# Gated hybrid layer: block attention, spatial gating, projections and residual

A Trainium2 kernel in Tile, and a series of changes to it. Each change is traced through the code, then its result is given.

The kernel walks a list `G` of 120 weight slabs, each [128, 2048], which the sync queue loads into four `raw` slots; ScalarE and VectorE split every slab, or blocks and block sums of it, into a high and a low float32r half two entries ahead of its matmuls. Each product with a slab is formed from three matmuls into PSUM banks, and the quad entries after `q` with `kp` in `SK` use a seven-product block scheme whose partial results `early` and `final` combine. The `q` quad runs on the unnormalised input and is scaled by `rstd` afterwards, while the normalised halves are prepared meanwhile. Attention, spatial gating and transposes are queued with `at` and run after chosen entries, on `big` and `unit` slots. Tile derives the semaphores and slot waits, and `manual_schedule` keeps the Activation and DVE order as written until entry 8.

## The reference

~~~python
import jax, jax.numpy as jnp
from jax import lax
import numpy as np
D_MODEL = 2048
BATCH = 1
SEQ = 256
DEPTH = 1
N_ATT_HEADS = 8
HEAD_DIM = 128
ATT_WIDTH = N_ATT_HEADS * HEAD_DIM
MOBA_BLOCK = 256
MOBA_TOPK = 3
Q_CHUNK = 128
N_SGU_GROUPS = 8
SGU_GROUP_DIM = 128
SGU_WIDTH = N_SGU_GROUPS * SGU_GROUP_DIM
SGU_CHUNK = 128
IN_SPLITS = (ATT_WIDTH, ATT_WIDTH, ATT_WIDTH, ATT_WIDTH,
             SGU_WIDTH, SGU_WIDTH, SGU_WIDTH,
             D_MODEL, D_MODEL)
IN_WIDTH = 4 * ATT_WIDTH + 3 * SGU_WIDTH + 2 * D_MODEL
EPS = 1e-6
NEG_INF = -1e30
kernel_name = "hybrid_moba_gmlp_gated_layer"
def rms_norm(x, g):
    xf = x.astype(jnp.float32)
    y = xf * lax.rsqrt(jnp.mean(xf * xf, axis=-1, keepdims=True) + EPS)
    return (y * g.astype(jnp.float32)).astype(x.dtype)
def moba_attention(q, k, v):
    B, S, H, Dh = q.shape
    nb = -(-S // MOBA_BLOCK)
    s_pad = nb * MOBA_BLOCK
    topk = min(MOBA_TOPK, nb)
    nc = S // Q_CHUNK
    scale = Dh ** -0.5
    qh = q.transpose(0, 2, 1, 3)
    pad = ((0, 0), (0, 0), (0, s_pad - S), (0, 0))
    kh = jnp.pad(k.transpose(0, 2, 1, 3), pad)
    vh = jnp.pad(v.transpose(0, 2, 1, 3), pad)
    k_blocks = kh.reshape(B, H, nb, MOBA_BLOCK, Dh)
    v_blocks = vh.reshape(B, H, nb, MOBA_BLOCK, Dh)
    k_mean = jnp.mean(k_blocks.astype(jnp.float32), axis=3)
    q_chunks = qh.reshape(B, H, nc, Q_CHUNK, Dh).transpose(2, 0, 1, 3, 4)
    bi = jnp.arange(B)[:, None, None, None]
    hi = jnp.arange(H)[None, :, None, None]
    blk_ids = jnp.arange(nb)
    def one_chunk(args):
        qc, c = args
        q_pos = c * Q_CHUNK + jnp.arange(Q_CHUNK)
        cur = (c * Q_CHUNK) // MOBA_BLOCK
        gate = jnp.einsum('bhqd,bhnd->bhqn', qc.astype(jnp.float32), k_mean)
        gate = jnp.where(blk_ids < cur, gate, NEG_INF)
        _, idx = lax.top_k(gate, topk)
        valid = idx < cur
        k_sel = k_blocks[bi, hi, idx]
        v_sel = v_blocks[bi, hi, idx]
        s_past = jnp.einsum('bhqd,bhqknd->bhqkn', qc, k_sel,
                            preferred_element_type=jnp.float32) * scale
        s_past = jnp.where(valid[..., None], s_past, NEG_INF)
        k_own = lax.dynamic_index_in_dim(k_blocks, cur, axis=2, keepdims=False)
        v_own = lax.dynamic_index_in_dim(v_blocks, cur, axis=2, keepdims=False)
        s_own = jnp.einsum('bhqd,bhnd->bhqn', qc, k_own,
                           preferred_element_type=jnp.float32) * scale
        key_pos = cur * MOBA_BLOCK + jnp.arange(MOBA_BLOCK)
        s_own = jnp.where(key_pos[None, :] <= q_pos[:, None], s_own, NEG_INF)
        logits = jnp.concatenate(
            [s_past.reshape(B, H, Q_CHUNK, topk * MOBA_BLOCK), s_own], axis=-1)
        p = jax.nn.softmax(logits, axis=-1)
        p_past = p[..., :topk * MOBA_BLOCK].reshape(B, H, Q_CHUNK, topk, MOBA_BLOCK)
        p_own = p[..., topk * MOBA_BLOCK:]
        o = (jnp.einsum('bhqkn,bhqknd->bhqd', p_past.astype(v_sel.dtype), v_sel)
             + jnp.einsum('bhqn,bhnd->bhqd', p_own.astype(v_own.dtype), v_own))
        return o.astype(qc.dtype)
    out = lax.map(one_chunk, (q_chunks, jnp.arange(nc, dtype=jnp.int32)))
    return out.transpose(1, 0, 3, 2, 4).reshape(B, S, H * Dh)
def spatial_gating(u, v, v_norm_g, w_s, b_s):
    B, S, _ = u.shape
    n = S // SGU_CHUNK
    vg = rms_norm(v.reshape(B, S, N_SGU_GROUPS, SGU_GROUP_DIM), v_norm_g)
    vg = vg.reshape(B, n, SGU_CHUNK, N_SGU_GROUPS, SGU_GROUP_DIM)
    causal = jnp.tril(jnp.ones((SGU_CHUNK, SGU_CHUNK), dtype=bool))
    w = jnp.where(causal[None], w_s, jnp.zeros((), w_s.dtype))
    mixed = jnp.einsum('gts,bnsgc->bntgc', w, vg) + b_s.T[:, :, None]
    return u * mixed.reshape(B, S, SGU_WIDTH)
def hybrid_layer(x, norm_g, w_in, q_norm_g, k_norm_g, sgu_norm_g, w_s, b_s,
                 w_proj_a, w_proj_b, w_out):
    B, S, _ = x.shape
    h = rms_norm(x, norm_g)
    proj = h @ w_in
    cuts = [int(c) for c in np.cumsum(IN_SPLITS)[:-1]]
    q, k, v, z_a, u_b, v_b, z_b, g_a, g_b = jnp.split(proj, cuts, axis=-1)
    q = rms_norm(q.reshape(B, S, N_ATT_HEADS, HEAD_DIM), q_norm_g)
    k = rms_norm(k.reshape(B, S, N_ATT_HEADS, HEAD_DIM), k_norm_g)
    v = v.reshape(B, S, N_ATT_HEADS, HEAD_DIM)
    att = moba_attention(q, k, v)
    y_a = (att * jax.nn.silu(z_a)) @ w_proj_a
    sgu = spatial_gating(jax.nn.gelu(u_b), jax.nn.gelu(v_b), sgu_norm_g, w_s, b_s)
    y_b = (sgu * jax.nn.silu(z_b)) @ w_proj_b
    merged = jax.nn.sigmoid(g_a) * y_a + jax.nn.sigmoid(g_b) * y_b
    return x + merged @ w_out
def setup_inputs(seed: int = 0) -> dict:
    key = jax.random.key(seed)
    ks = jax.random.split(key, 12)
    f32 = jnp.float32
    x = jax.random.normal(ks[0], (BATCH, SEQ, D_MODEL), f32)
    norm_g = 1.0 + 0.02 * jax.random.normal(ks[1], (DEPTH, D_MODEL), f32)
    w_in = jax.random.normal(ks[2], (DEPTH, D_MODEL, IN_WIDTH), f32) * D_MODEL ** -0.5
    q_norm_g = 1.0 + 0.02 * jax.random.normal(ks[3], (DEPTH, HEAD_DIM), f32)
    k_norm_g = 1.0 + 0.02 * jax.random.normal(ks[4], (DEPTH, HEAD_DIM), f32)
    sgu_norm_g = 1.0 + 0.02 * jax.random.normal(ks[5], (DEPTH, SGU_GROUP_DIM), f32)
    w_spatial = jax.random.normal(ks[6], (DEPTH, N_SGU_GROUPS, SGU_CHUNK, SGU_CHUNK), f32) * SGU_CHUNK ** -0.5
    b_spatial = 1.0 + 0.1 * jax.random.normal(ks[7], (DEPTH, N_SGU_GROUPS, SGU_CHUNK), f32)
    w_proj_a = jax.random.normal(ks[8], (DEPTH, ATT_WIDTH, D_MODEL), f32) * ATT_WIDTH ** -0.5
    w_proj_b = jax.random.normal(ks[9], (DEPTH, SGU_WIDTH, D_MODEL), f32) * SGU_WIDTH ** -0.5
    w_out = jax.random.normal(ks[10], (DEPTH, D_MODEL, D_MODEL), f32) * D_MODEL ** -0.5
    return {"x": x, "norm_g": norm_g, "w_in": w_in, "q_norm_g": q_norm_g,
            "k_norm_g": k_norm_g, "sgu_norm_g": sgu_norm_g, "w_spatial": w_spatial,
            "b_spatial": b_spatial, "w_proj_a": w_proj_a, "w_proj_b": w_proj_b,
            "w_out": w_out}
def reference(x, norm_g, w_in, q_norm_g, k_norm_g, sgu_norm_g, w_spatial, b_spatial,
              w_proj_a, w_proj_b, w_out):
    for l in range(DEPTH):
        x = hybrid_layer(x, norm_g[l], w_in[l], q_norm_g[l], k_norm_g[l], sgu_norm_g[l],
                         w_spatial[l], b_spatial[l], w_proj_a[l], w_proj_b[l], w_out[l])
    return x
_drawn_inputs = setup_inputs
def setup_inputs(seed=0):
    import zlib
    import numpy as np
    out = dict(_drawn_inputs(seed))
    spreads = {}
    factors = {'norm_g': 6.342, 'q_norm_g': 8.0, 'k_norm_g': 8.0, 'sgu_norm_g': 8.0, 'b_spatial': 2.845}
    for name, (base, spread) in spreads.items():
        noise = np.random.default_rng([zlib.crc32(name.encode()), seed]).standard_normal(out[name].shape)
        drawn = base * np.exp(spread * noise) if base else spread * noise
        out[name] = __import__('jax').numpy.asarray(drawn.astype(out[name].dtype))
    for name, factor in factors.items():
        out[name] = (out[name] * factor).astype(out[name].dtype)
    return out
~~~

## The kernel

This version passes the check below.

~~~python
from contextlib import ExitStack
import numpy as np
import concourse.bacc as bacc
import concourse.bass as bass
import concourse.tile as tile
from concourse import mybir
from concourse.bass_utils import run_bass_kernel_spmd
from concourse.masks import make_identity
from concourse._compat import with_exitstack
F32 = mybir.dt.float32
F32R = mybir.dt.float32r
BF16 = mybir.dt.bfloat16
U8 = mybir.dt.uint8
AF = mybir.ActivationFunctionType
ALU = mybir.AluOpType
AX = mybir.AxisListType
P = 128
S = 256
D = 2048
KT = D // P
H = 8
EPS = 1e-6
NEG_INF = -1e30
ATT_SCALE = P ** -0.5
WORDS = 2048
B = 512
COLS = {"q": 0, "k": 1024, "v": 2048, "za": 3072, "ub": 4096, "vb": 5120, "zb": 6144,
        "ga": 7168, "gb": 9216}
SK = (0, 1, 2, 3)
MIXED = (4, 5, 0, 1, 6, 2, 3, 7)
PLAIN = (0, 1, 2, 3, 4, 5, 6, 7)
NVEC = KT + 2 + H
def schedule():
    s = []
    def quad(name, c, order):
        s.extend(("quad", name, c, kp, n) for n, kp in enumerate(order))
    quad("q", 0, PLAIN)
    for name in ("k", "v", "za", "vb", "ub", "zb"):
        quad(name, 0, MIXED)
    for c in range(4):
        quad("g", c, MIXED)
        s.extend(("proj", "proj", c, q, q) for q in range(4))
    for c in range(4):
        s.extend(("out", "out", c, q, q) for q in range(4))
    return s
@with_exitstack
def hybrid_layer_kernel(
    ctx: ExitStack,
    tc: tile.TileContext,
    w: bass.AP,
    xT: bass.AP,
    x: bass.AP,
    wsT: bass.AP,
    sg: bass.AP,
    out: bass.AP,
):
    nc = tc.nc
    G = schedule()
    NG = len(G)
    const = ctx.enter_context(tc.tile_pool(name="const", bufs=1))
    big = ctx.enter_context(tc.tile_pool(name="big", bufs=10))
    unit = ctx.enter_context(tc.tile_pool(name="unit", bufs=10))
    wpool = ctx.enter_context(tc.tile_pool(name="wpool", bufs=6))
    small = ctx.enter_context(tc.tile_pool(name="small", bufs=4))
    psum = ctx.enter_context(tc.tile_pool(name="psum", bufs=1, space=bass.MemoryType.PSUM))
    def slot(dtype, name):
        return big.tile([P, WORDS], dtype, tag="big", name=name)
    def u(name, dtype=F32):
        return unit.tile([P, B], dtype, tag="u", name=name)
    def bank(b, name):
        return psum.tile([P, B], F32, tag=f"b{b}", name=name)
    def f(ap):
        return ap.bitcast(F32)
    raw, wh, wl, th, tl = {}, {}, {}, {}, {}
    def strassen(i):
        return i < NG and G[i][0] == "quad" and G[i][1] != G[0][1] and G[i][3] in SK
    def load_piece(i, a, b):
        nc.sync.dma_start(raw[i][:, a:b], w[i, :, a:b])
    def new_raw(i):
        raw[i] = wpool.tile([P, WORDS], F32, tag="raw", bufs=4, name=f"raw{i}")
    def load(i, pieces=1):
        if i >= NG:
            return
        new_raw(i)
        n = WORDS // pieces
        for a in range(pieces):
            load_piece(i, a * n, (a + 1) * n)
    def halve(h, l, r):
        nc.scalar.copy(h, r)
        nc.vector.tensor_tensor(l, r, f(h), op=ALU.subtract)
    def split(i, pieces=1, js=None):
        if i >= NG:
            return
        r = raw[i]
        if not strassen(i):
            if i not in wh:
                wh[i] = wpool.tile([P, WORDS], F32R, tag="wh", bufs=3, name=f"wh{i}")
                wl[i] = wpool.tile([P, WORDS], F32R, tag="wl", bufs=3, name=f"wl{i}")
            n = WORDS // pieces
            for j in js or range(pieces):
                sl = slice(j * n, (j + 1) * n)
                halve(wh[i][:, sl], wl[i][:, sl], r[:, sl])
            return
        t = wpool.tile([P, WORDS], F32, tag="raw", bufs=4, name=f"t{i}")
        two = t[:, 0:2 * B].rearrange("p (a n) -> p a n", a=2)
        nc.vector.tensor_tensor(two, r[:, B:3 * B].rearrange("p (a n) -> p a n", a=2),
                                r[:, None, 0:B].to_broadcast([P, 2, B]), op=ALU.add)
        nc.vector.tensor_tensor(t[:, 2 * B:3 * B], t[:, 0:B], r[:, 2 * B:3 * B], op=ALU.add)
        nc.vector.tensor_tensor(t[:, 3 * B:], t[:, 2 * B:3 * B], r[:, 3 * B:], op=ALU.add)
        wh[i] = wpool.tile([P, 3 * B], F32R, tag="whp", bufs=2, name=f"whp{i}")
        wl[i] = wpool.tile([P, 3 * B], F32R, tag="wlp", bufs=2, name=f"wlp{i}")
        halve(wh[i], wl[i], r[:, B:])
        th[i] = wpool.tile([P, WORDS], F32R, tag="wh", bufs=3, name=f"th{i}")
        tl[i] = wpool.tile([P, WORDS], F32R, tag="wl", bufs=3, name=f"tl{i}")
        halve(th[i], tl[i], t)
    X = {}
    def heads(ap):
        return ap.rearrange("p (h d) -> p h d", d=P)
    xv = const.tile([P, NVEC + S], F32, name="xv")
    vec = xv[:, 0:NVEC]
    xt = [slot(F32, f"xt{i}").rearrange("p (k t) -> p k t", t=S) for i in range(2)]
    xu_h, xu_l = [], []
    def load_x(p0, p1):
        nc.sync.dma_start(xt[p0 // 8][:, p0 % 8:(p1 - 1) % 8 + 1, :],
                          xT[:, NVEC + p0 * S:NVEC + p1 * S].rearrange("p (k t) -> p k t", t=S))
    new_raw(0)
    nc.sync.dma_start(xv, xT[:, 0:NVEC + S])
    load_piece(0, 0, B)
    load_piece(0, B, 2 * B)
    load_x(1, 2)
    load_piece(0, 2 * B, WORDS)
    load_x(2, 4)
    load(1, pieces=2)
    load_x(4, 8)
    load(2, pieces=2)
    load_x(8, 12)
    load(3)
    load_x(12, 16)
    xn = [slot(F32, f"xnat{m}") for m in range(2)]
    for m in range(2):
        nc.sync.dma_start(xn[m], x[m * P:(m + 1) * P, :])
    for i in range(2):
        xu_h.append(slot(F32R, f"xuh{i}").rearrange("p (k t) -> p k t", t=S))
        xu_l.append(slot(F32R, f"xul{i}").rearrange("p (k t) -> p k t", t=S))
    warm = unit.tile([P, B], BF16, tag="u", name="warm")
    nc.vector.memset(warm, 0.0)
    ps_w = bank(0, "ps_w")
    for _ in range(8):
        nc.tensor.matmul(ps_w, warm[:, 0:P], warm, start=True, stop=True)
    def split_x(kp, js=None):
        i, a = kp // 4, 2 * (kp % 4)
        for j in js or range(2):
            src = xv[:, NVEC:] if kp + j == 0 else xt[i][:, a + j, :]
            nc.scalar.activation(xt[i][:, a + j, :], src, AF.Copy, scale=vec[:, 2 * kp + j:2 * kp + j + 1])
        sl = slice(a + js[0], a + js[0] + 1) if js else slice(a, a + 2)
        src = xt[i][:, sl, :]
        nc.scalar.copy(xu_h[i][:, sl, :], src)
        nc.vector.tensor_tensor(xu_l[i][:, sl, :], src, f(xu_h[i][:, sl, :]), op=ALU.subtract)
    ident = const.tile([P, P], F32, name="ident")
    make_identity(nc, ident)
    mhalf = const.tile([P, 8], F32, name="mhalf")
    nc.gpsimd.memset(mhalf, -0.5)
    tri_f = u("tri_f").rearrange("p (h t) -> p h t", t=P)
    nc.gpsimd.memset(tri_f, 1.0)
    nc.gpsimd.affine_select(out=tri_f, in_=tri_f, pattern=[[0, 4], [-1, P]], base=0,
                            channel_multiplier=1, compare_op=ALU.is_ge, fill=0.0)
    tri = const.tile([P, 4, P], U8, name="tri")
    nc.gpsimd.tensor_copy(tri, tri_f)
    gain = const.tile([P, P], F32, name="gain")
    def load_mix():
        X["ws"] = [u(f"ws{c}") for c in range(2)]
        for c in range(2):
            t = heads(X["ws"][c])
            nc.sync.dma_start(t, wsT[:, 4 * c:4 * c + 4, :])
            nc.gpsimd.affine_select(out=t, in_=t, pattern=[[0, 4], [1, P]], base=0,
                                    channel_multiplier=-1, compare_op=ALU.is_ge, fill=0.0)
        nc.sync.dma_start(gain, bass.AP(tensor=sg.tensor, offset=sg.offset, ap=[[0, P], [1, P]]))
    rstd = const.tile([P, 2], F32, name="rstd")
    R = xv[:, NVEC:]
    ssum = const.tile([P, 2], F32, name="ssum")
    def rsqrt(dst, src, n, count):
        ms = small.tile([P, 8], F32, tag="ms", name="ms")
        nc.vector.tensor_scalar(ms[:, :n], src, 1.0 / count, EPS, op0=ALU.mult, op1=ALU.add)
        nc.gpsimd.tensor_tensor(dst, ms[:, :n], mhalf[:, :n], op=ALU.pow)
    def stats():
        for m in range(2):
            nc.scalar.activation(xn[m], xn[m], AF.Square, accum_out=ssum[:, m:m + 1])
        rsqrt(rstd, ssum, 2, D)
    def stats_row():
        ps = bank(0, "ps_R")
        for m in range(2):
            nc.tensor.transpose(ps[:, m * P:(m + 1) * P], rstd[:, m:m + 1].to_broadcast([P, P]), ident)
        nc.scalar.copy(R, ps[:, 0:S])
    xh, xl = [None, None], [None, None]
    Fs, Fh, Fl = None, None, None
    def normalise(i):
        src = xt[i]
        nc.vector.tensor_tensor(src, src, R[:, None, :].to_broadcast([P, 8, S]), op=ALU.mult)
    def halves_x(i):
        xh[i] = slot(F32R, f"xh{i}").rearrange("p (k t) -> p k t", t=S)
        xl[i] = slot(F32R, f"xl{i}").rearrange("p (k t) -> p k t", t=S)
        nc.scalar.copy(xh[i], xt[i])
        nc.vector.tensor_tensor(xl[i], xt[i], f(xh[i]), op=ALU.subtract)
    def forms():
        nonlocal Fs
        Fs = slot(F32, "F").rearrange("p (a k t) -> p a k t", a=4, t=P)
        X = xt[0].rearrange("p (k h) t -> p k h t", h=2)
        a11, a12, a21, a22 = X[:, :, 0, 0:P], X[:, :, 1, 0:P], X[:, :, 0, P:], X[:, :, 1, P:]
        F = [Fs[:, a] for a in range(4)]
        nc.vector.tensor_tensor(F[0], a22, a21, op=ALU.subtract)
        nc.vector.scalar_tensor_tensor(F[1], F[0], -1.0, a11, op0=ALU.mult, op1=ALU.subtract)
        nc.vector.tensor_tensor(F[2], a11, a21, op=ALU.subtract)
        nc.vector.tensor_tensor(F[3], a12, F[1], op=ALU.add)
    def halves_f():
        nonlocal Fh, Fl
        Fh = slot(F32R, "Fh").rearrange("p (a k t) -> p a k t", a=4, t=P)
        Fl = slot(F32R, "Fl").rearrange("p (a k t) -> p a k t", a=4, t=P)
        nc.scalar.copy(Fh, Fs)
        nc.vector.tensor_tensor(Fl, Fs, f(Fh), op=ALU.subtract)
    def three(acc, hi, lo, bh, bl, start, stop, first=False):
        order = ((lo, bh), (hi, bh), (hi, bl))
        if first:
            order = ((hi, bh), (lo, bh), (hi, bl))
        for n, (a, b) in enumerate(order):
            nc.tensor.matmul(acc, a, b, start=(start and n == 0), stop=(stop and n == 2))
    BLK = {"12": 0, "11": 1, "22": 2, "21": 3}
    def direct(L, hs, ls, i, kp, start, stop):
        t, a = kp // 4, 2 * (kp % 4)
        order = [(c, kh) for c in range(4) for kh in range(2)]
        if i == 0:
            order = [(c, kh) for kh in range(2) for col in (1, 0) for c in (col, 2 + col)]
        for c, kh in order:
            r, col = c // 2, c % 2
            hi = hs[t][:, a + kh, r * P:(r + 1) * P]
            lo = ls[t][:, a + kh, r * P:(r + 1) * P]
            o = BLK[f"{kh + 1}{col + 1}"] * B
            three(L[c], hi, lo, wh[i][:, o:o + B], wl[i][:, o:o + B], start and kh == 0, stop and kh == 1,
                  first=(i == 0))
    def seven(E, L, i, kp, first, last, started):
        a = 2 * (kp % 4)
        def A(kh, r):
            return xh[0][:, a + kh, r * P:(r + 1) * P], xl[0][:, a + kh, r * P:(r + 1) * P]
        def Fm(n):
            return Fh[:, n, kp % 4, :], Fl[:, n, kp % 4, :]
        def W(b):
            o = (BLK[b] - 1) * B
            return wh[i][:, o:o + B], wl[i][:, o:o + B]
        def T(n):
            return th[i][:, n * B:(n + 1) * B], tl[i][:, n * B:(n + 1) * B]
        for acc, (hi, lo), (bh, bl) in ((L[0], A(1, 0), W("21")), (L[1], Fm(3), W("22")), (L[2], A(1, 1), T(3))):
            three(acc, hi, lo, bh, bl, not started, False)
        for acc, (hi, lo), (bh, bl) in ((E[0], A(0, 0), W("11")), (E[1], Fm(1), T(2)), (E[2], Fm(2), T(1)),
                                       (E[3], Fm(0), T(0))):
            three(acc, hi, lo, bh, bl, first, last)
    def early(E, name):
        c11, h, c22, c12 = (u(f"{name}_{n}") for n in ("c11", "h", "c22", "c12"))
        nc.scalar.copy(c11, E[0])
        nc.vector.tensor_tensor(h, E[1], c11, op=ALU.add)
        nc.vector.tensor_tensor(c12, E[3], h, op=ALU.add)
        nc.vector.tensor_tensor(h, E[2], h, op=ALU.add)
        nc.vector.tensor_tensor(c22, E[3], h, op=ALU.add)
        return c11, c12, h, c22
    def final(L, e):
        c11, c12, h, c22 = e
        nc.vector.tensor_tensor(c11, L[0], c11, op=ALU.add)
        nc.vector.tensor_tensor(c12, L[1], c12, op=ALU.subtract)
        nc.vector.tensor_tensor(h, L[2], h, op=ALU.add)
        nc.vector.tensor_tensor(c22, L[3], c22, op=ALU.subtract)
        return [[c11, c12], [h, c22]]
    def sums(C, name):
        for m in range(2):
            for c in range(2):
                ss = small.tile([P, 4], F32, tag="ss", bufs=8, name="ss")
                junk = u("junk")
                for h in range(4):
                    nc.scalar.activation(junk[:, h * P:(h + 1) * P], C[m][c][:, h * P:(h + 1) * P], AF.Square,
                                         accum_out=ss[:, h:h + 1])
                rs = small.tile([P, 4], F32, tag="rs", bufs=8, name="rs")
                rsqrt(rs, ss, 4, P)
                X["rs", name, m, c] = rs
    def norm_qk(name):
        C = X[name]
        for m in range(2):
            for c in range(2):
                for h in range(4):
                    sl = C[m][c][:, h * P:(h + 1) * P]
                    nc.scalar.activation(sl, sl, AF.Copy, scale=X["rs", name, m, c][:, h:h + 1])
    def norm_v():
        C = X["vb"]
        for m in range(2):
            for c in range(2):
                for h in range(4):
                    sl = C[m][c][:, h * P:(h + 1) * P]
                    nc.vector.scalar_tensor_tensor(sl, sl, X["rs", "vb", m, c][:, h:h + 1], gain,
                                                   op0=ALU.mult, op1=ALU.mult)
    def func(name, fn):
        for m in range(2):
            for c in range(2):
                nc.scalar.activation(X[name][m][c], X[name][m][c], fn)
    def transpose4(b, src, name):
        ps = bank(b, name)
        for h in range(4):
            nc.tensor.transpose(ps[:, h * P:(h + 1) * P], src[:, h * P:(h + 1) * P], ident)
        return ps.rearrange("p (h t) -> p h t", t=P)
    def turn_qk(name, banks):
        dst = X[name + "T"] = slot(F32, name + "T").rearrange("p (h t) -> p h t", t=S)
        col = KT + (0 if name == "q" else 1)
        for n, (m, c) in enumerate(((0, 0), (1, 0), (0, 1), (1, 1))):
            ps = transpose4(banks[n], X[name][m][c], f"ps_{name}T{m}{c}")
            nc.scalar.activation(dst[:, 4 * c:4 * c + 4, m * P:(m + 1) * P], ps, AF.Copy, scale=vec[:, col:col + 1])
    def score(banks):
        X["S1"] = slot(F32, "S1").rearrange("p (h t) -> p h t", t=S)
        for hg in range(2):
            X["S0", hg] = u(f"S0{hg}").rearrange("p (h t) -> p h t", t=P)
            nc.gpsimd.memset(X["S0", hg], NEG_INF)
        nc.gpsimd.memset(X["S1"][:, :, P:], NEG_INF)
        qT, kT = X["qT"], X["kT"]
        n = 0
        for hg in range(2):
            for c, b in ((0, 0), (1, 0), (1, 1)):
                ps = bank(banks[n % 4], f"ps_s{c}{hg}{b}")
                n += 1
                for h in range(4):
                    nc.tensor.matmul(ps[:, h * P:(h + 1) * P], qT[:, 4 * hg + h, c * P:(c + 1) * P],
                                     kT[:, 4 * hg + h, b * P:(b + 1) * P], start=True, stop=True)
                pv = ps.rearrange("p (h t) -> p h t", t=P)
                dst = X["S0", hg] if c == 0 else X["S1"][:, 4 * hg:4 * hg + 4, b * P:(b + 1) * P]
                if b < c:
                    nc.scalar.copy(dst, pv)
                else:
                    nc.vector.copy_predicated(dst, tri, pv)
    def softmax(hg):
        for c in range(2):
            s = X["S0", hg] if c == 0 else X["S1"][:, 4 * hg:4 * hg + 4, :]
            mx = small.tile([P, 4], F32, tag="mx", name="mx")
            nc.vector.reduce_max(mx, s, axis=AX.X)
            nm = small.tile([P, 4], F32, tag="nm", name="nm")
            nc.vector.tensor_scalar_mul(nm, mx, -ATT_SCALE)
            sm = small.tile([P, 4], F32, tag="sm", name="sm")
            for h in range(4):
                nc.scalar.activation(s[:, h, :], s[:, h, :], AF.Exp, bias=nm[:, h:h + 1], scale=ATT_SCALE,
                                     accum_out=sm[:, h:h + 1])
            rc = X["rc", c, hg] = small.tile([P, 4], F32, tag="rc", bufs=4, name="rc")
            nc.vector.reciprocal(rc, sm)
    def turn_p(hg, banks):
        pt = X["PT", hg] = slot(F32, f"PT{hg}")[:, 0:12 * P].rearrange("p (n h t) -> p n h t", n=3, t=P)
        for n, (c, b) in enumerate(((0, 0), (1, 0), (1, 1))):
            s = X["S0", hg] if c == 0 else X["S1"][:, 4 * hg:4 * hg + 4, :]
            ps = bank(banks[n], f"ps_p{hg}{n}")
            for h in range(4):
                nc.tensor.transpose(ps[:, h * P:(h + 1) * P], s[:, h, b * P:(b + 1) * P], ident)
            nc.scalar.copy(pt[:, n], ps.rearrange("p (h t) -> p h t", t=P))
    def attend(hg, banks):
        v, pt = X["v"], X["PT", hg]
        for c in range(2):
            ps = bank(banks[c], f"ps_a{hg}{c}")
            for h in range(4):
                sl = slice(h * P, (h + 1) * P)
                nc.tensor.matmul(ps[:, sl], pt[:, c, h, :], v[0][hg][:, sl], start=True, stop=(c == 0))
                if c == 1:
                    nc.tensor.matmul(ps[:, sl], pt[:, 2, h, :], v[1][hg][:, sl], start=False, stop=True)
            za = X["za"][c][hg]
            for h in range(4):
                sl = slice(h * P, (h + 1) * P)
                nc.vector.scalar_tensor_tensor(za[:, sl], ps[:, sl], X["rc", c, hg][:, h:h + 1], za[:, sl],
                                               op0=ALU.mult, op1=ALU.mult)
    def mix(banks):
        for c in range(2):
            for m in range(2):
                vn = X["vb"][m][c]
                ps = bank(banks[2 * c + m], f"ps_m{c}{m}")
                for j in range(4):
                    sl = slice(j * P, (j + 1) * P)
                    nc.tensor.matmul(ps[:, sl], X["ws"][c][:, sl], vn[:, sl], start=True, stop=True)
                for j in range(4):
                    sl = slice(j * P, (j + 1) * P)
                    g = KT + 2 + 4 * c + j
                    nc.scalar.activation(vn[:, sl], ps[:, sl], AF.Identity, bias=vec[:, g:g + 1])
    def spatial():
        for m in range(2):
            for c in range(2):
                nc.vector.tensor_tensor(X["ub"][m][c], X["ub"][m][c], X["vb"][m][c], op=ALU.mult)
    def gate_b():
        for m in range(2):
            for c in range(2):
                nc.vector.tensor_tensor(X["zb"][m][c], X["zb"][m][c], X["ub"][m][c], op=ALU.mult)
    def halves(dst_h, dst_l, ps):
        nc.scalar.copy(dst_h, ps)
        nc.vector.tensor_tensor(dst_l, ps, f(dst_h), op=ALU.subtract)
    def turn_z(name, banks):
        X[name + "h"] = slot(F32R, name + "h").rearrange("p (k t) -> p k t", t=S)
        X[name + "l"] = slot(F32R, name + "l").rearrange("p (k t) -> p k t", t=S)
        for n, (m, c) in enumerate(((0, 0), (1, 0), (0, 1), (1, 1))):
            ps = transpose4(banks[n % len(banks)], X[name][m][c], f"ps_{name}{m}{c}")
            d = (slice(None), slice(4 * c, 4 * c + 4), slice(m * P, (m + 1) * P))
            halves(X[name + "h"][d], X[name + "l"][d], ps)
    def turn_m(c, banks):
        t = slot(F32R, f"mT{c}").rearrange("p (a k t) -> p a k t", a=2, t=S)
        X["mT", c] = t
        for m in range(2):
            ps = transpose4(banks[m], X["m", c][m], f"ps_mT{c}{m}")
            halves(t[:, 0, :, m * P:(m + 1) * P], t[:, 1, :, m * P:(m + 1) * P], ps)
    def merge(c, Y):
        g = X["g", c]
        for m in range(2):
            nc.vector.tensor_tensor(g[m][0], Y[m], g[m][0], op=ALU.mult)
        for m in range(2):
            nc.vector.tensor_tensor(g[m][1], Y[2 + m], g[m][1], op=ALU.mult)
            nc.vector.tensor_tensor(g[m][0], g[m][0], g[m][1], op=ALU.add)
        X["m", c] = [g[0][0], g[1][0]]
    def mm_rows(acc, hl, i, kts, k0, first, last, by_row=False):
        order = [(kk, m) for kk in range(4) for m in range(2)]
        if by_row:
            order = [(kk, m) for m in range(2) for kk in range(4)]
        for kk, m in order:
            hi, lo = hl(k0 + kk, m)
            three(acc[m], hi, lo, wh[i][:, kk * B:(kk + 1) * B], wl[i][:, kk * B:(kk + 1) * B],
                  first and kk == 0, last and kk == 3)
    xres = {}
    def load_res(c):
        for m in range(2):
            xres[c, m] = u(f"xres{c}{m}")
            nc.scalar.dma_start(xres[c, m], x[m * P:(m + 1) * P, c * B:(c + 1) * B])
    def post_out(c, m, acc):
        o = xres[c, m]
        pieces = 2 if (c, m) == (3, 1) else 1
        n = B // pieces
        for a in range(pieces):
            sl = slice(a * n, (a + 1) * n)
            nc.vector.tensor_tensor(o[:, sl], acc[:, sl], o[:, sl], op=ALU.add)
            nc.sync.dma_start(out[m * P:(m + 1) * P, c * B + a * n:c * B + (a + 1) * n], o[:, sl])
    first = {}
    for i, g in enumerate(G):
        first.setdefault((g[1], g[2]), i)
    later = {}
    def at(i, fn, *a):
        later.setdefault(i, []).append((fn, a))
    free = {}
    def aux(fn, *a, n0=0, n1=4):
        fn(*a, free["banks"][n0:n1])
    i0 = first["q", 0]
    at(i0 + 2, stats)
    at(i0 + 3, stats_row)
    at(i0 + 4, normalise, 1)
    at(i0 + 4, halves_x, 1)
    at(i0 + 5, normalise, 0)
    at(i0 + 5, forms)
    at(i0 + 6, halves_x, 0)
    at(i0 + 6, halves_f)
    i0 = first["k", 0]
    at(i0 + 1, sums, None, "q")
    at(i0 + 3, norm_qk, "q")
    i0 = first["v", 0]
    at(i0 + 0, turn_qk, "q", None)
    at(i0 + 1, sums, None, "k")
    at(i0 + 3, norm_qk, "k")
    i0 = first["za", 0]
    at(i0 + 0, turn_qk, "k", None)
    at(i0 + 1, score, None)
    at(i0 + 2, softmax, 0)
    at(i0 + 2, softmax, 1)
    i0 = first["vb", 0]
    at(i0 + 0, turn_p, 0, None)
    at(i0 + 0, turn_p, 1, None)
    at(i0 + 0, func, "za", AF.Silu)
    at(i0 + 1, attend, 0, None)
    at(i0 + 1, attend, 1, None)
    at(i0 + 3, load_mix)
    i0 = first["ub", 0]
    at(i0 + 0, turn_z, "za", None)
    at(i0 + 1, func, "vb", AF.Gelu_apprx_tanh)
    at(i0 + 2, sums, None, "vb")
    at(i0 + 4, norm_v)
    i0 = first["zb", 0]
    at(i0 + 0, mix, None)
    at(i0 + 1, func, "ub", AF.Gelu_apprx_tanh)
    at(i0 + 2, spatial)
    i0 = first["g", 0]
    at(i0 + 1, func, "zb", AF.Silu)
    at(i0 + 2, gate_b)
    at(first["proj", 0] + 0, turn_z, "zb", "late")
    at(first["proj", 3] + 1, turn_m, 0, "L01")
    at(first["proj", 3] + 1, turn_m, 1, "L23")
    at(first["proj", 3] + 3, turn_m, 2, "L23")
    at(first["out", 0] + 1, turn_m, 3, "L23")
    for c in range(4):
        at(first["out", 0] + 4 * c - 2, load_res, c)
    ordered = ExitStack()
    ordered.enter_context(tc.manual_schedule(engines={mybir.EngineType.Activation, mybir.EngineType.DVE}))
    split_x(0, [0])
    split(0, 4, [0])
    split(0, 4, [1])
    split_x(0, [1])
    split(0, 4, [2])
    split(0, 4, [3])
    for kp in range(1, 4):
        split_x(kp)
        if kp < 2:
            split(kp, 4)
    E, L = [0, 2, 4, 3], [1, 5, 6, 7]
    e = None
    for i, (kind, name, c, kp, n) in enumerate(G):
        if i == 8:
            ordered.close()
        if i:
            load(i + 3)
        split(i + 2, 2 if i == 0 else 1)
        if i < 4:
            split_x(i + 4)
        plain = i < 8
        if kind == "quad":
            if n == 0:
                if i and G[i - 1][0] == "quad":
                    E, L = L, E
                Lt = [bank(b, f"acc_{name}{c}_{j}") for j, b in enumerate(L)]
                Et = None
            if not plain and kp in SK and Et is None:
                Et = [bank(b, f"seven_{name}{c}_{j}") for j, b in enumerate(E)]
            if kp in SK and not plain:
                seven(Et, Lt, i, kp, kp == SK[0], kp == SK[-1], n > 0)
                if kp == SK[-1]:
                    e = early(Et, f"{name}{c}")
            else:
                direct(Lt, xu_h if plain else xh, xu_l if plain else xl, i, kp, n == 0, n == 7)
            if n == 7:
                if plain:
                    X[name] = [[u(f"{name}{m}{j}") for j in range(2)] for m in range(2)]
                    for j in range(4):
                        nc.scalar.activation(X[name][j // 2][j % 2], Lt[j], AF.Copy, scale=rstd[:, j // 2:j // 2 + 1])
                elif name == "g":
                    X["g", c] = final(Lt, e)
                    for m in range(2):
                        for j in range(2):
                            nc.scalar.activation(X["g", c][m][j], X["g", c][m][j], AF.Sigmoid)
                else:
                    X[name] = final(Lt, e)
        elif kind == "proj":
            if n % 2 == 0:
                Y = (Y if n else []) + [bank(E[n + m], f"y{n}_{c}{m}") for m in range(2)]
            z = ("za", "zb")[n // 2]
            def hl(k, m):
                return (X[z + "h"][:, k, m * P:(m + 1) * P], X[z + "l"][:, k, m * P:(m + 1) * P])
            mm_rows(Y[n // 2 * 2:], hl, i, None, 4 * (n % 2), n % 2 == 0, n % 2 == 1)
            if n == 3:
                merge(c, Y)
        else:
            if n == 0:
                ob = (L[0:2], L[2:4], E[0:2], E[2:4])[c]
                acc = [bank(b, f"acc_out{c}_{m}") for m, b in enumerate(ob)]
            def hl(k, m):
                t = X["mT", k // 4]
                return t[:, 0, k % 4, m * P:(m + 1) * P], t[:, 1, k % 4, m * P:(m + 1) * P]
            mm_rows(acc, hl, i, None, 4 * n, n == 0, n == 3, by_row=(i == NG - 1))
            if n == 3:
                for m in range(2):
                    post_out(c, m, acc[m])
        for fn, a in later.pop(i, []):
            a = list(a)
            if fn is sums:
                a[0] = X[a[1]]
            elif a and fn in (turn_qk, score, turn_p, attend, turn_z, mix, turn_m):
                if a[-1] is None:
                    a[-1] = list(E)
                    if fn is turn_p and a[0] == 1:
                        a[-1] = [E[3], E[0], E[1]]
                    if fn is attend:
                        a[-1] = E[2 * a[0]:]
                elif a[-1] == "late":
                    a[-1] = E[2:4]
                elif a[-1] == "L01":
                    a[-1] = L[0:2]
                elif a[-1] == "L23":
                    a[-1] = L[2:4]
            fn(*a)
def weight_stream(w_in, w_proj_a, w_proj_b, w_out):
    g = []
    wi = w_in.reshape(KT, P, -1)
    wo = w_out.reshape(KT, P, -1)
    pa = w_proj_a.reshape(8, P, -1)
    pb = w_proj_b.reshape(8, P, -1)
    for kind, name, c, kp, n in schedule():
        if kind == "quad":
            if name == "g":
                c0 = [COLS["ga"] + c * B, COLS["gb"] + c * B]
            else:
                c0 = [COLS[name], COLS[name] + B]
            blk = {f"{a + 1}{b + 1}": wi[kp + 8 * a, :, c0[b]:c0[b] + B] for a in range(2) for b in range(2)}
            g.append(np.concatenate([blk["12"], blk["11"], blk["22"], blk["21"]], axis=1))
        else:
            src = wo if kind == "out" else (pa, pb)[n // 2]
            q = n if kind == "out" else n % 2
            g.append(src[4 * q:4 * q + 4, :, c * B:(c + 1) * B].transpose(1, 0, 2).reshape(P, WORDS))
    return np.ascontiguousarray(np.stack(g))
def kernel(x, norm_g, w_in, q_norm_g, k_norm_g, sgu_norm_g, w_spatial, b_spatial,
           w_proj_a, w_proj_b, w_out):
    x = np.asarray(x)
    xs = x[0]
    pair = [kp + 8 * h for kp in range(8) for h in range(2)]
    ins = {
        "w": weight_stream(*(np.asarray(a)[0] for a in (w_in, w_proj_a, w_proj_b, w_out))),
        "xT": np.ascontiguousarray(np.concatenate(
            [np.asarray(norm_g)[0].reshape(KT, P)[pair].T, np.asarray(q_norm_g)[0][:, None],
             np.asarray(k_norm_g)[0][:, None], np.asarray(b_spatial)[0].T,
             xs.reshape(S, KT, P)[:, pair].transpose(2, 1, 0).reshape(P, KT * S)], axis=1)),
        "x": np.ascontiguousarray(xs),
        "wsT": np.ascontiguousarray(np.asarray(w_spatial)[0].transpose(2, 0, 1)),
        "sg": np.ascontiguousarray(np.asarray(sgu_norm_g)[0]),
    }
    nc = bacc.Bacc("TRN2", target_bir_lowering=False, num_devices=1)
    args = [nc.dram_tensor(f"in_{n}", a.shape, mybir.dt.from_np(a.dtype), kind="ExternalInput").ap()
            for n, a in ins.items()]
    args.append(nc.dram_tensor("out_0", (S, D), F32, kind="ExternalOutput").ap())
    with tile.TileContext(nc) as tc:
        hybrid_layer_kernel(tc, *args)
    r = run_bass_kernel_spmd(nc, [{f"in_{n}": a for n, a in ins.items()}], core_ids=[0])
    return r.results[0]["out_0"].reshape(x.shape)
~~~

## The check

Each version is built for the chip and then run in the instruction-level simulator with its race detector on. The run must end, and the outputs must be finite and agree with the reference within bounds. A version can fail by a data race (a PSUM bank conflict among them), a semaphore race, a deadlock, NaN or inf, wrong values, a read of memory that it has not written, or a refusal by the build. The simulator fills memory that was never written with NaN and refuses most reads of bytes that still belong to an earlier tile. Tile gives a tile its slot at its first write; tiles of one tag take their slots in the order in which the code first writes them, while other ready work may be reordered; a deadlock over slots is found when the kernel is built.

## Change 1, to the kernel above

~~~diff
--- before.py
+++ after.py
@@ -116,25 +116,23 @@
     X = {}
     def heads(ap):
         return ap.rearrange("p (h d) -> p h d", d=P)
-    xv = const.tile([P, NVEC + S], F32, name="xv")
-    vec = xv[:, 0:NVEC]
+    vec = const.tile([P, NVEC], F32, name="vec")
     xt = [slot(F32, f"xt{i}").rearrange("p (k t) -> p k t", t=S) for i in range(2)]
     xu_h, xu_l = [], []
     def load_x(p0, p1):
         nc.sync.dma_start(xt[p0 // 8][:, p0 % 8:(p1 - 1) % 8 + 1, :],
                           xT[:, NVEC + p0 * S:NVEC + p1 * S].rearrange("p (k t) -> p k t", t=S))
     new_raw(0)
-    nc.sync.dma_start(xv, xT[:, 0:NVEC + S])
-    load_piece(0, 0, B)
-    load_piece(0, B, 2 * B)
-    load_x(1, 2)
-    load_piece(0, 2 * B, WORDS)
+    nc.sync.dma_start(vec, xT[:, 0:NVEC])
+    load_x(0, 2)
+    load_piece(0, 0, 512)
+    load_piece(0, 512, 1024)
     load_x(2, 4)
+    load_piece(0, 1024, WORDS)
+    load_x(4, 8)
     load(1, pieces=2)
-    load_x(4, 8)
+    load_x(8, 12)
     load(2, pieces=2)
-    load_x(8, 12)
-    load(3)
     load_x(12, 16)
     xn = [slot(F32, f"xnat{m}") for m in range(2)]
     for m in range(2):
@@ -147,15 +145,14 @@
     ps_w = bank(0, "ps_w")
     for _ in range(8):
         nc.tensor.matmul(ps_w, warm[:, 0:P], warm, start=True, stop=True)
-    def split_x(kp, js=None):
+    def split_x(kp):
         i, a = kp // 4, 2 * (kp % 4)
-        for j in js or range(2):
-            src = xv[:, NVEC:] if kp + j == 0 else xt[i][:, a + j, :]
-            nc.scalar.activation(xt[i][:, a + j, :], src, AF.Copy, scale=vec[:, 2 * kp + j:2 * kp + j + 1])
-        sl = slice(a + js[0], a + js[0] + 1) if js else slice(a, a + 2)
-        src = xt[i][:, sl, :]
-        nc.scalar.copy(xu_h[i][:, sl, :], src)
-        nc.vector.tensor_tensor(xu_l[i][:, sl, :], src, f(xu_h[i][:, sl, :]), op=ALU.subtract)
+        for j in range(2):
+            nc.scalar.activation(xt[i][:, a + j, :], xt[i][:, a + j, :], AF.Copy,
+                                 scale=vec[:, 2 * kp + j:2 * kp + j + 1])
+        src = xt[i][:, a:a + 2, :]
+        nc.scalar.copy(xu_h[i][:, a:a + 2, :], src)
+        nc.vector.tensor_tensor(xu_l[i][:, a:a + 2, :], src, f(xu_h[i][:, a:a + 2, :]), op=ALU.subtract)
     ident = const.tile([P, P], F32, name="ident")
     make_identity(nc, ident)
     mhalf = const.tile([P, 8], F32, name="mhalf")
@@ -176,7 +173,7 @@
                                     channel_multiplier=-1, compare_op=ALU.is_ge, fill=0.0)
         nc.sync.dma_start(gain, bass.AP(tensor=sg.tensor, offset=sg.offset, ap=[[0, P], [1, P]]))
     rstd = const.tile([P, 2], F32, name="rstd")
-    R = xv[:, NVEC:]
+    R = const.tile([P, S], F32, name="R")
     ssum = const.tile([P, 2], F32, name="ssum")
     def rsqrt(dst, src, n, count):
         ms = small.tile([P, 8], F32, tag="ms", name="ms")
@@ -226,16 +223,14 @@
     BLK = {"12": 0, "11": 1, "22": 2, "21": 3}
     def direct(L, hs, ls, i, kp, start, stop):
         t, a = kp // 4, 2 * (kp % 4)
-        order = [(c, kh) for c in range(4) for kh in range(2)]
-        if i == 0:
-            order = [(c, kh) for kh in range(2) for col in (1, 0) for c in (col, 2 + col)]
-        for c, kh in order:
+        for c in range(4):
             r, col = c // 2, c % 2
-            hi = hs[t][:, a + kh, r * P:(r + 1) * P]
-            lo = ls[t][:, a + kh, r * P:(r + 1) * P]
-            o = BLK[f"{kh + 1}{col + 1}"] * B
-            three(L[c], hi, lo, wh[i][:, o:o + B], wl[i][:, o:o + B], start and kh == 0, stop and kh == 1,
-                  first=(i == 0))
+            for kh in range(2):
+                hi = hs[t][:, a + kh, r * P:(r + 1) * P]
+                lo = ls[t][:, a + kh, r * P:(r + 1) * P]
+                o = BLK[f"{kh + 1}{col + 1}"] * B
+                three(L[c], hi, lo, wh[i][:, o:o + B], wl[i][:, o:o + B], start and kh == 0, stop and kh == 1,
+                      first=(i == 0))
     def seven(E, L, i, kp, first, last, started):
         a = 2 * (kp % 4)
         def A(kh, r):
@@ -485,28 +480,18 @@
     at(first["out", 0] + 1, turn_m, 3, "L23")
     for c in range(4):
         at(first["out", 0] + 4 * c - 2, load_res, c)
-    ordered = ExitStack()
-    ordered.enter_context(tc.manual_schedule(engines={mybir.EngineType.Activation, mybir.EngineType.DVE}))
-    split_x(0, [0])
-    split(0, 4, [0])
-    split(0, 4, [1])
-    split_x(0, [1])
-    split(0, 4, [2])
-    split(0, 4, [3])
-    for kp in range(1, 4):
-        split_x(kp)
-        if kp < 2:
-            split(kp, 4)
+    with tc.manual_schedule(engines={mybir.EngineType.Activation, mybir.EngineType.DVE}):
+        for kp in range(4):
+            split_x(kp)
+            if kp < 2:
+                split(kp, 2)
     E, L = [0, 2, 4, 3], [1, 5, 6, 7]
     e = None
     for i, (kind, name, c, kp, n) in enumerate(G):
-        if i == 8:
-            ordered.close()
-        if i:
-            load(i + 3)
-        split(i + 2, 2 if i == 0 else 1)
         if i < 4:
             split_x(i + 4)
+        load(i + 3, pieces=2 if i < 2 else 1)
+        split(i + 2)
         plain = i < 8
         if kind == "quad":
             if n == 0:
~~~

The change reworks the startup: `vec` and `R` become separate tiles, `load_x`, `load_piece` and `load` are reordered, `split_x` handles slab pairs, `direct` uses one loop order, and `manual_schedule` covers only the prologue. Two things are to be checked: whether every `xt` slab is loaded and scaled exactly once before its readers, and whether the `raw` tiles get their four slots without a circular wait.

The loads `load_x(0, 2)`, `load_x(2, 4)` and `load_x(4, 8)` fill slabs 0 to 7 of `xt[0]`; `load_x(8, 12)` and `load_x(12, 16)` fill the eight of `xt[1]`. `split_x(kp)` scales slabs `a` and `a + 1` with `vec` columns 2kp and 2kp + 1. The prologue covers kp 0 to 3 and iterations 0 to 3 cover 4 to 7. Each pair is therefore loaded once and scaled once before `direct` needs it at i = kp, and `normalise` first follows at iteration 4.

`raw0` to `raw2` are written in the prologue and `raw3` at i = 0, which fills `bufs=4`. `raw4` at i = 1 takes the slot of `raw0`, read only by `split(0, 2)` in the prologue. From i = 5 the order is raw8, raw9, raw10, raw11, t10, raw12, t11: `t11` takes over `raw10`, read by `split(10)` one iteration earlier. Those splits wait on `wh` slots, freed by matmuls of iteration i - 1. Every wait points backwards in the code, so no circle closes.

In `const`, `vec` (128 bytes rounded) and `R` (1,024) replace the 1,152 of `xv`.

Verdict: it passes the check.

Result: the version passed the check.

## Change 2, to the kernel above

~~~diff
--- before.py
+++ after.py
@@ -176,7 +176,7 @@
                                     channel_multiplier=-1, compare_op=ALU.is_ge, fill=0.0)
         nc.sync.dma_start(gain, bass.AP(tensor=sg.tensor, offset=sg.offset, ap=[[0, P], [1, P]]))
     rstd = const.tile([P, 2], F32, name="rstd")
-    R = xv[:, NVEC:]
+    R = const.tile([P, S], F32, name="R")
     ssum = const.tile([P, 2], F32, name="ssum")
     def rsqrt(dst, src, n, count):
         ms = small.tile([P, 8], F32, tag="ms", name="ms")
~~~

The change gives `R` its own `[P, S]` tile in the `const` pool in place of the columns of `xv` after `NVEC`. Two things are to be checked: whether all pools together, with the added tile, fit in the SBUF bytes usable per partition, and whether `stats_row` writes all of `R` before `normalise` reads it.

Per partition, with each tile rounded up to 32 bytes, `const` held 1,152 for `xv`, 512 each for `ident`, `tri` and `gain`, and 32 each for `mhalf`, `rstd` and `ssum`: 2,784 bytes. `R` with 256 fp32 columns makes it 3,808. `big` takes 10 × 8,192 = 81,920 and `unit` 10 × 2,048 = 20,480. `wpool` takes ten slots of 8,192 for `raw`, `wh` and `wl` and four of 6,144 for `whp` and `wlp`: 106,496.

These four pools come to 212,704 bytes. The Trainium skill's SBUF page gives 224 KiB less 16 KiB of DMA scratch, 208 KiB or 212,992 bytes, so at most 288 remain. `small` has 36 slots of 32 bytes: eight each for `ss` and `rs`, four each for `ms`, `mx`, `nm`, `sm` and `rc`. That is 1,152 bytes, and it does not fit.

`stats_row` fills 2 × 128 columns of `ps` and copies `ps[:, 0:S]` into `R` at iteration 3, ahead of `normalise` at 4, so the contents are in order. The kernel cannot be built for want of space in `small`.

Verdict: the build refuses it.

Result: the version was refused by the build.

~~~text
ValueError: Not enough space for pool "small" with 1.125 kb per partition, max_allocated=0 in MemoryType.SB. There was 0.125 kb per partition left
  Pool allocated at kernel.py:64
  line 614, in kernel: hybrid_layer_kernel(tc, *args)
~~~

## Change 3, on top of change 1

~~~diff
--- before.py
+++ after.py
@@ -116,7 +116,8 @@
     X = {}
     def heads(ap):
         return ap.rearrange("p (h d) -> p h d", d=P)
-    vec = const.tile([P, NVEC], F32, name="vec")
+    xv = const.tile([P, NVEC + S], F32, name="xv")
+    vec = xv[:, 0:NVEC]
     xt = [slot(F32, f"xt{i}").rearrange("p (k t) -> p k t", t=S) for i in range(2)]
     xu_h, xu_l = [], []
     def load_x(p0, p1):
~~~

The change replaces the `vec` tile by an `xv` tile of `NVEC + S` columns and makes `vec` a view of its first `NVEC` columns, with `R` remaining a separate tile. Two things are to be checked: whether every column of `xv` that is read has been loaded, and whether the `const` tiles and the other pools fit in the SBUF bytes usable per partition.

`nc.sync.dma_start(vec, xT[:, 0:NVEC])` fills columns 0 to 25 of `xv`. `split_x` reads columns 0 to 15, `turn_qk` 16 and 17, and `mix` reads `g = KT + 2 + 4 * c + j`, 18 to 25. The 256 columns behind them are never loaded, but `R` is a tile of its own and no line reads them. Every column that is read has been loaded.

In the version it starts from, `vec` takes 26 × 4 = 104 bytes, rounded to 128, and `xv` now takes 282 × 4 = 1,128, rounded to 1,152. With `R` at 1,024, `ident`, `tri` and `gain` at 512 each and three tiles of 32, `const` grows from 2,784 to 3,808 bytes. `big` adds 81,920, `unit` 20,480 and `wpool` 106,496, together 212,704.

The Trainium skill's SBUF page leaves 224 - 16 = 208 KiB, 212,992 bytes, so at most 288 are left. `small` asks for 36 slots of 32 bytes, 1,152. The unread columns of `xv` cost the space that `small` needs, and the build has no room for that pool.

Verdict: the build refuses it.

Result: the version was refused by the build.

~~~text
ValueError: Not enough space for pool "small" with 1.125 kb per partition, max_allocated=0 in MemoryType.SB. There was 0.125 kb per partition left
  Pool allocated at kernel.py:64
  line 600, in kernel: hybrid_layer_kernel(tc, *args)
~~~

## Change 4, on top of change 1

~~~diff
--- before.py
+++ after.py
@@ -163,14 +163,12 @@
                             channel_multiplier=1, compare_op=ALU.is_ge, fill=0.0)
     tri = const.tile([P, 4, P], U8, name="tri")
     nc.gpsimd.tensor_copy(tri, tri_f)
+    ws = const.tile([P, H, P], F32, name="ws")
     gain = const.tile([P, P], F32, name="gain")
     def load_mix():
-        X["ws"] = [u(f"ws{c}") for c in range(2)]
-        for c in range(2):
-            t = heads(X["ws"][c])
-            nc.sync.dma_start(t, wsT[:, 4 * c:4 * c + 4, :])
-            nc.gpsimd.affine_select(out=t, in_=t, pattern=[[0, 4], [1, P]], base=0,
-                                    channel_multiplier=-1, compare_op=ALU.is_ge, fill=0.0)
+        nc.sync.dma_start(ws, wsT)
+        nc.gpsimd.affine_select(out=ws, in_=ws, pattern=[[0, H], [1, P]], base=0,
+                                channel_multiplier=-1, compare_op=ALU.is_ge, fill=0.0)
         nc.sync.dma_start(gain, bass.AP(tensor=sg.tensor, offset=sg.offset, ap=[[0, P], [1, P]]))
     rstd = const.tile([P, 2], F32, name="rstd")
     R = const.tile([P, S], F32, name="R")
@@ -188,32 +186,29 @@
         for m in range(2):
             nc.tensor.transpose(ps[:, m * P:(m + 1) * P], rstd[:, m:m + 1].to_broadcast([P, P]), ident)
         nc.scalar.copy(R, ps[:, 0:S])
-    xh, xl = [None, None], [None, None]
-    Fs, Fh, Fl = None, None, None
+    xh, xl = [None, None], xt
+    Fh, Fl = None, None
     def normalise(i):
-        src = xt[i]
+        src = f(xt[i])
         nc.vector.tensor_tensor(src, src, R[:, None, :].to_broadcast([P, 8, S]), op=ALU.mult)
     def halves_x(i):
         xh[i] = slot(F32R, f"xh{i}").rearrange("p (k t) -> p k t", t=S)
-        xl[i] = slot(F32R, f"xl{i}").rearrange("p (k t) -> p k t", t=S)
-        nc.scalar.copy(xh[i], xt[i])
-        nc.vector.tensor_tensor(xl[i], xt[i], f(xh[i]), op=ALU.subtract)
+        nc.scalar.copy(xh[i], f(xt[i]))
+        nc.vector.tensor_tensor(xl[i], f(xt[i]), f(xh[i]), op=ALU.subtract)
     def forms():
-        nonlocal Fs
-        Fs = slot(F32, "F").rearrange("p (a k t) -> p a k t", a=4, t=P)
-        X = xt[0].rearrange("p (k h) t -> p k h t", h=2)
+        nonlocal Fh, Fl
+        Fl = slot(F32R, "Fl").rearrange("p (a k t) -> p a k t", a=4, t=P)
+        Fh = slot(F32R, "Fh").rearrange("p (a k t) -> p a k t", a=4, t=P)
+        X = f(xt[0]).rearrange("p (k h) t -> p k h t", h=2)
         a11, a12, a21, a22 = X[:, :, 0, 0:P], X[:, :, 1, 0:P], X[:, :, 0, P:], X[:, :, 1, P:]
-        F = [Fs[:, a] for a in range(4)]
+        F = [f(Fl[:, a]) for a in range(4)]
         nc.vector.tensor_tensor(F[0], a22, a21, op=ALU.subtract)
         nc.vector.scalar_tensor_tensor(F[1], F[0], -1.0, a11, op0=ALU.mult, op1=ALU.subtract)
         nc.vector.tensor_tensor(F[2], a11, a21, op=ALU.subtract)
         nc.vector.tensor_tensor(F[3], a12, F[1], op=ALU.add)
     def halves_f():
-        nonlocal Fh, Fl
-        Fh = slot(F32R, "Fh").rearrange("p (a k t) -> p a k t", a=4, t=P)
-        Fl = slot(F32R, "Fl").rearrange("p (a k t) -> p a k t", a=4, t=P)
-        nc.scalar.copy(Fh, Fs)
-        nc.vector.tensor_tensor(Fl, Fs, f(Fh), op=ALU.subtract)
+        nc.scalar.copy(Fh, f(Fl))
+        nc.vector.tensor_tensor(Fl, f(Fl), f(Fh), op=ALU.subtract)
     def three(acc, hi, lo, bh, bl, start, stop, first=False):
         order = ((lo, bh), (hi, bh), (hi, bl))
         if first:
~~~

The change moves the mixing weights into one `const` tile `ws`, lets `xl` reuse `xt`, and builds the forms in `Fl`, dropping `Fs`. Two things are to be checked: whether `ws` fits beside the other pools and is the buffer that `mix` reads, and whether `xl`, as an alias of `xt`, has the dtype and contents that the matmuls in `seven` and `direct` need.

`ws` adds 8 × 128 × 4 = 4,096 bytes to `const`, and the pools of the version it starts from already sum to 212,832 bytes of about 208 KiB. `mix` still reads `X["ws"][c][:, sl]`, a key that no line sets now. Both are faults, but neither is met first: pool sizes are settled only after the last tile of each tag is requested, and `mix` is called at `first["zb", 0]`, iteration 48.

`xt` holds `slot(F32, ...)` tiles, and `xl` is now that same list. The contents are in order: `forms` reads `xt[0]` at iteration 5 and `halves_x(0)` overwrites it with the low half at 6. The dtype stays `F32`, while `xh[i]` and `wh[i]` are `F32R`.

At i = 8 kp is 4, outside `SK`, so `direct` runs with `xh` and `xl`. `lo` is a view of `xt[1]` in `F32`, and `three` without `first` begins with `(lo, bh)`. A matmul with a float32 or float32r input must have both inputs in one dtype. The build stops at this first product.

Verdict: the build refuses it.

Result: the version was refused by the build.

~~~text
AssertionError: matmul: lhsT has dtype dt.float32 and rhs dt.float32r; when either input is float32 or float32r both must have the same dtype (the compiler back end fails NEFF generation with NCC_IBIR034 "Mixing of 32-bit and non-32-bit Matmult inputs not supported"); tensor_copy one operand into a tile of the other's dtype
  line 594, in kernel: hybrid_layer_kernel(tc, *args)
  line 504, in hybrid_layer_kernel: direct(Lt, xu_h if plain else xh, xu_l if plain else xl, i, kp, n == 0, n == 7)
  line 227, in direct: three(L[c], hi, lo, wh[i][:, o:o + B], wl[i][:, o:o + B], start and kh == 0, stop and kh == 1,
  line 217, in three: nc.tensor.matmul(acc, a, b, start=(start and n == 0), stop=(stop and n == 2))
~~~
